# A change to a kernel

A Trainium2 kernel in Tile for eight cores. Each change is traced through the code before it is run; then its result is given, and at the end why.

## The inputs

From the reference program:

~~~python
D_MODEL = 1024
BATCH = 1
SEQ = 1024
DEPTH = 2
GRID_W = 64
CTX_LEN = 256
N_MIXERS = 2
HEAD_DIM = 64
N_HEADS = D_MODEL // HEAD_DIM
A_KV_HEADS = 4
A_GROUPS = N_HEADS // A_KV_HEADS
A_WINDOW = 128
A_BLOCK = 128
A_INNER = N_HEADS * HEAD_DIM
A_KV_DIM = A_KV_HEADS * HEAD_DIM
A_IN_DIM = 2 * A_INNER + 2 * A_KV_DIM
B_KH_MAX = 8
B_KW = 16
B_QW = 16
B_REG_W = 2 * B_KW
B_INNER = N_HEADS * HEAD_DIM
B_IN_DIM = 4 * B_INNER
ROPE_BASE = 10000.0
LN_EPS = 1e-5
NEG_INF = -1e30
DEEPNORM_ALPHA = (2.0 * DEPTH) ** 0.25
DEEPNORM_BETA = (8.0 * DEPTH) ** -0.25
N_LAYERS_A = (DEPTH + 1) // 2
N_LAYERS_B = DEPTH // 2
kernel_name = "hybrid_window_gqa_neighbourhood_diffusion_trunk"
_drawn_inputs = setup_float32
def setup_float32(seed: int = 0) -> dict:
    key = jax.random.key(0)
    ks = jax.random.split(key, 14)
    f32 = jnp.float32
    d = D_MODEL
    return {
        "x": jax.random.normal(ks[0], (BATCH, SEQ, d), f32),
        "c": jax.random.normal(ks[1], (BATCH, d), f32),
        "ctx": jax.random.normal(ks[2], (BATCH, CTX_LEN, d), f32),
        "c_ctx": jax.random.normal(ks[3], (d,), f32),
        "w_ada": jax.random.normal(ks[4], (DEPTH, d, 3 * d), f32) * d ** -0.5,
        "b_ada": 0.01 * jax.random.normal(ks[5], (DEPTH, 3 * d), f32),
        "ln_g": 1.0 + 0.05 * jax.random.normal(ks[6], (DEPTH, d), f32),
        "ln_b": 0.02 * jax.random.normal(ks[7], (DEPTH, d), f32),
        "a_w_in": jax.random.normal(ks[8], (N_LAYERS_A, d, A_IN_DIM), f32) * d ** -0.5,
        "a_w_out": jax.random.normal(ks[9], (N_LAYERS_A, A_INNER, d), f32) * (A_INNER ** -0.5 * DEEPNORM_BETA),
        "a_sink": 0.5 * jax.random.normal(ks[10], (N_LAYERS_A, N_HEADS), f32),
        "b_w_in": jax.random.normal(ks[11], (N_LAYERS_B, d, B_IN_DIM), f32) * d ** -0.5,
        "b_w_out": jax.random.normal(ks[12], (N_LAYERS_B, B_INNER, d), f32) * (B_INNER ** -0.5 * DEEPNORM_BETA),
        "b_rel_bias": 0.5 * jax.random.normal(ks[13], (N_LAYERS_B, N_HEADS, 2 * B_KH_MAX - 1, 2 * B_KW - 1), f32),
    }
def setup_float32(seed=0):
    import zlib
    import numpy as np
    out = dict(_drawn_inputs(seed))
    spreads = {}
    factors = {'b_ada': 8.0, 'a_sink': 34.269, 'b_rel_bias': 4.999, 'ctx': 2.826}
    for name, (base, spread) in spreads.items():
        noise = np.random.default_rng([zlib.crc32(name.encode()), seed]).standard_normal(out[name].shape)
        drawn = base * np.exp(spread * noise) if base else spread * noise
        out[name] = __import__('jax').numpy.asarray(drawn.astype(out[name].dtype))
    for name, factor in factors.items():
        out[name] = (out[name] * factor).astype(out[name].dtype)
    return out
def setup_inputs():
    return {k: jnp.asarray(v).astype(jnp.bfloat16) for k, v in setup_float32(0).items()}
~~~

## The kernel

This version passes the check below. Parts that the changes do not touch are left out, as marked.

~~~python
import math
import ml_dtypes
import numpy as np
import concourse.bass as bass
from concourse.libnrt import get_dma_mask_from_physical, logical_to_physical_core_id
from concourse.replica_groups import CoreAddress
from concourse import mybir
BF = mybir.dt.bfloat16
F32 = mybir.dt.float32
ACT = mybir.ActivationFunctionType
ALU = mybir.AluOpType
NPBF = ml_dtypes.bfloat16
GROUPS = [list(range(8))]
ALPHA = (2.0 * 2) ** 0.25
EPS = 1e-5
CORES = ("core_a", "core_b", "hbm")
CS = (0, 8, 24, 32)
TYPE = (0, 1, 1, 2)
OFF = (0, -8, -16)
NEG = -1e30
def input_shard_spec():
    return {
        "w_ada": (None, None, CORES),
        "b_ada": (None, CORES),
        "b_rel_bias": (None, CORES, None, None),
    }
def rope_tables():
    t = np.arange(1024)
    inv = 10000.0 ** (-np.arange(16) / 16.0)
    ang = np.zeros((64, 1024))
    for d in range(64):
        pos = (t // 64) if d < 32 else (t % 64)
        ang[d] = pos * inv[d % 16]
    ang = np.concatenate([ang, ang], 0)
    return np.cos(ang).astype(NPBF), np.sin(ang).astype(NPBF)
def rope_perm():
    m = np.zeros((128, 128), np.float32)
    for base in range(0, 128, 32):
        for i in range(16):
            m[base + 16 + i, base + i] = -1.0
            m[base + i, base + 16 + i] = 1.0
    return m.astype(NPBF)
def halo_masks():
    kl = np.arange(128)[:, None]
    ql = np.arange(128)[None, :]
    out = np.zeros((2, 128, 2, 128), np.float32)
    out[0, :, 0, :] = kl <= ql
    out[1, :, 1, :] = ql <= kl
    return out.astype(NPBF)
UNITS = ((0, 0, 8, 0, 0), (1, 0, 8, 1, 0), (3, 8, 8, 2, 0), (2, 8, 8, 3, 0), (2, 4, 4, 4, 0), (1, 8, 4, 4, 64))
# ... lines 51 to 66 left out
def ap_of(t, off, dims):
    base = t[:] if not isinstance(t, bass.AP) else t
    return bass.AP(base.tensor, base.offset + off, [list(base.ap[0])] + [list(d) for d in dims])
def kernel(tc, ins, outs):
    nc = tc.nc
    PE, V, S, G = nc.tensor, nc.vector, nc.scalar, nc.gpsimd
    SY = nc.sync
# ... lines 74 to 80 left out
    scr = nc.dram_tensor("scr_bias", (2, 640), BF)
    pid = SY.partition_id()
    kvh = pid // 2
    def ld(out, in_):
        return tc.keep_in_program_order(SY.dma_start(out=out, in_=in_))
    half = pid % 2
    with tc.sbuf_pool(name="sb", bufs=1) as sb, tc.psum_pool(name="ps", bufs=1) as ps:
        with tc.block(schedule_with_timeline_sim=True):
            def mm2(name="mm"):
                return ps.tile([128, 2, 512], F32, name=name, tag="mm", bufs=2)
            def pj(name="pj"):
                return ps.tile([128, 512], F32, name=name, tag="pj", bufs=3)
            def tp(name="tp"):
                return ps.tile([128, 1024], BF, name=name, tag="tp", bufs=1)
            cin = sb.tile([16, 128], BF, name="cin")
            ld(out=cin[0:8, :], in_=ins["c"][0, :].rearrange("(k p) -> k p", p=128))
            ld(out=cin[8:16, :], in_=ins["c_ctx"][:].rearrange("(k p) -> k p", p=128))
            ident = sb.tile([128, 128], BF, name="ident")
            ld(out=ident[:], in_=c_ident[:, :])
            wada = [sb.tile([128, 8, 384], BF, name=f"wada{i}", tag=f"wada{i}") for i in range(2)]
            ld(out=wada[0][:], in_=ins["w_ada"][0].rearrange("(k p) n -> p k n", p=128))
            oth = sb.tile([38, 128], BF, name="oth")
            ld(out=oth[0:6, :], in_=ins["b_ada"].rearrange("l (j p) -> (l j) p", p=128))
            xrt = sb.tile([128, 7, 1024], BF, name="xrt", tag="big1")
            wa = sb.tile([128, 8, 704], BF, name="wa", tag="wa")
            awin = ins["a_w_in"][0].rearrange("(k p) n -> p k n", p=128)
            def ldx(s, src):
                ld(out=xrt[:, s, :], in_=src)
            ld(out=wa[:, :, 0:64], in_=awin[:, :, bass.ds(kvh * 64 + 1024, 64)])
            for s in range(4):
                ldx(s, ins["x"][0, bass.ds(half * 512 + s * 128, 128), :])
            ct = sb.tile([16, 128], F32, name="ct")
            S.activation(ct[:], cin[:], ACT.Tanh, scale=0.5)
            csl = sb.tile([16, 128], BF, name="csl")
# ... lines 115 to 117 left out
            cT = sb.tile([128, 2, 8], BF, name="cT")
# ... lines 119 to 121 left out
            bada = sb.tile([128, 2, 3], F32, name="bada")
            V.tensor_copy(bada[:], cp2[:, 0:6].rearrange("p (l j) -> p l j", l=2))
            ma = [sb.tile([128, 8, 6], F32, name=f"ma{i}") for i in range(2)]
            ml = [sb.tile([128, 3, 2], F32, name=f"ml{i}") for i in range(2)]
            def ada(i):
                mp = pj("mp")
                for j in range(3):
                    for k in range(8):
                        PE.matmul(mp[:, 2 * j:2 * j + 2], wada[i][:, k, 128 * j:128 * j + 128], cT[:, :, k], start=(k == 0), stop=(k == 7))
                V.tensor_tensor(ml[i][:], mp[:, 0:6].rearrange("p (j v) -> p j v", j=3), bada[:, i, :].unsqueeze(2).to_broadcast([128, 3, 2]), ALU.add)
                with tc.collective(replica_groups=GROUPS, shared_outs=[ma[i][:]], sems=1) as cc:
                    inc = cc.remote_dma_broadcast_einops(ma[i][:], ml[i][:].rearrange("p j v -> p (j v)"), remote_sem=cc.sems[0], repeat="R p f -> S p R f")
                    cc.wait_inc(cc.sems[0], inc, acquire=[ma[i][:]])
                m = ma[i][:].rearrange("p r (j v) -> p (r j) v", v=2)
                return [m[:, 8 * j:8 * j + 8, :] for j in range(3)]
# ... lines 137 to 139 left out
            perm = sb.tile([128, 128], BF, name="perm")
            ld(out=perm[:], in_=c_perm[:, :])
            cos = sb.tile([128, 640], BF, name="cos", tag="s_cos")
            sin = sb.tile([128, 640], BF, name="sin", tag="s_sin")
# ... lines 144 to 152 left out
            bz = sb.tile([2, 640], BF, name="bz")
            V.memset(bz[:], 0.0)
            ld(out=bz[:, 64:529], in_=ins["b_rel_bias"][0].rearrange("h a b -> h (a b)"))
            hm = sb.tile([128, 2, 128], BF, name="hm")
            ld(out=hm[:].rearrange("p a n -> p (a n)"), in_=c_halo[bass.ds(half * 128, 128), :])
            sink = sb.tile([128, 4], BF, name="sink")
# ... lines 159 to 162 left out
            woa = sb.tile([128, 8, 1024], BF, name="woa", tag="woa")
            ld(out=woa[:], in_=ins["a_w_out"][0].rearrange("(k p) n -> p k n", p=128))
            def late_loads():
                mask = sb.tile([128, 3, 5, 128], BF, name="mask", tag="s_mask")
                V.tensor_scalar(mask[0:1, 0, 0, 0:1], ml[1][0:1, 0, 0:1], 0.0, None, ALU.mult)
                ld(out=mask[:], in_=c_mask[:, :].rearrange("p (t q n) -> p t q n", t=3, q=5))
                TT = sb.tile([128, 2, 376], BF, name="TT")
# ... lines 170 to 174 left out
                xo = sb.tile([128, 1024], BF, name="xo", tag="s_xo")
                ld(out=xo[0:64, :], in_=ins["x"][0, bass.ds(pid * 64, 64), :])
                ld(out=xo[64:128, :], in_=ins["x"][0, bass.ds(pid * 64 + 512, 64), :])
                co = sb.tile([32, 1024], BF, name="co")
                ld(out=co[0:16, :], in_=ins["ctx"][0, bass.ds(pid * 16, 16), :])
                ld(out=co[16:32, :], in_=ins["ctx"][0, bass.ds(pid * 16 + 128, 16), :])
                wb = sb.tile([128, 8, 512], BF, name="wb")
# ... lines 182 to 184 left out
                wob = sb.tile([128, 8, 1024], BF, name="wob")
# ... lines 186 to 188 left out
            xT = sb.tile([128, 8, 896], BF, name="xT", tag="big2")
            onep = sb.tile([128, 8, 2], F32, name="onep")
            shb = sb.tile([128, 8, 2], BF, name="shb")
            wv = [sb.tile([128, 8, 704], BF, name=f"wv{v}", tag=f"wv{v}") for v in range(2)]
            bq = sb.tile([128, 5, 2], F32, name="bq")
            bqs = sb.tile([128, 5, 2], F32, name="bqs")
            bv = sb.tile([128, 2, 64], F32, name="bv")
            qT = sb.tile([128, 2, 640], BF, name="qT", tag="s_qT")
            kT = sb.tile([128, 896], BF, name="kT", tag="s_kT")
            gs = sb.tile([128, 2, 640], BF, name="gs", tag="s_gs")
            va = sb.tile([128, 7, 65], BF, name="va")
            G.memset(va[:, :, 64:65], 1.0)
            qraw = sb.tile([128, 2, 512], BF, name="qraw", tag="s_qraw")
            kraw = sb.tile([128, 640], BF, name="kraw", tag="s_kraw")
            es = sb.tile([128, 4], F32, name="es")
            pcx = [sb.tile([128, 2, 2, 640], BF, name=f"pc{c}", tag=f"pc{c}") for c in range(2)]
            platt = sb.tile([128, 4, 2, 2, 384], BF, name="platt", tag="pl")
            plat = [platt[:, j] for j in range(4)]
            phl = sb.tile([128, 2, 2, 256], BF, name="phl")
            NX = 162
            oT = sb.tile([128, 8, NX], BF, name="oT", tag="s_oT")
            G.memset(oT[:, :, 160:162], 0.0)
            oTv = oT[:, :, 0:160].rearrange("p s (c n) -> p c s n", c=2)
            EB = sb.tile([128, 5, 2, 4, 128], BF, name="EB", tag="wv1")
            def warm(n, mov):
                w = mm2("warm")
                for _ in range(n):
                    PE.matmul(w[:, 0, :], ident[:], mov, start=True, stop=True)
            def xtr(b, eng, pool=None):
                t = tp("xt") if pool is None else ps.tile([128, 1024], BF, name="xt", tag="pj", bufs=3)
                for k in range(8):
                    PE.transpose(t[:, k * 128:(k + 1) * 128], xrt[:, b, k * 128:(k + 1) * 128], ident[:])
                def ev():
                    dst = xT[:, :, b * 128:(b + 1) * 128]
                    src = t[:].rearrange("p (k n) -> p k n", k=8)
                    if eng is S:
                        S.copy(dst, src)
                    else:
                        V.tensor_copy(dst, src)
                return ev
            def mod0(lo, hi, ks=8):
                for k in range(ks, 8):
                    S.activation(wv[0][:, k, lo:hi], wa[:, k, lo:hi], ACT.Copy, scale=onep[:, k, 0:1])
                for k in range(ks):
                    V.tensor_scalar(wv[0][:, k, lo:hi], wa[:, k, lo:hi], onep[:, k, 0:1], None, ALU.mult)
            def mod1(lo, hi):
                G.tensor_tensor(wv[1][:, :, lo:hi], wa[:, :, lo:hi], onep[:, :, 1:2].to_broadcast([128, 8, hi - lo]), ALU.mult)
            def bias(j0, j1):
                bp = pj("bp")
                for j in range(j0, j1):
                    for k in range(8):
                        PE.matmul(bp[:, 2 * j:2 * j + 2], wa[:, k, 128 * j:128 * j + 128], shb[:, k, :], start=(k == 0), stop=(k == 7))
                V.tensor_copy(bq[:, j0:j1, :], bp[:, 2 * j0:2 * j1].rearrange("p (j v) -> p j v", v=2))
                if j0 > 0:
                    V.tensor_scalar(bqs[:, j0:j1, :], bq[:, j0:j1, :], 0.125 if j0 == 1 else 0.5, None, ALU.mult)
            def bias_v():
                bvp = pj("bvp")
                for v in range(2):
                    for k in range(8):
                        PE.matmul(bvp[:, v * 64:v * 64 + 64], shb[:, k, v:v + 1].to_broadcast([128, 128]), wa[:, k, 640:704], start=(k == 0), stop=(k == 7))
                V.tensor_copy(bv[:], bvp[:, 0:128].rearrange("p (v n) -> p v n", v=2))
            def proj(j, o, n, v):
                p = pj()
                for k in range(8):
                    PE.matmul(p[:, 0:n], wv[v][:, k, 128 * j:128 * j + 128], xT[:, k, o:o + n], start=(k == 0), stop=(k == 7))
                return p
            def rope_mm(raw, n):
                rp = pj("rp")
                PE.matmul(rp[:, 0:n], perm[:], raw, start=True, stop=True)
                return rp
            def rope_dve(dst, raw, rp, co_, n):
                t2 = sb.tile([128, 512], BF, name="t2", tag="t2", bufs=2)
                V.tensor_tensor(t2[:, 0:n], raw, cos[:, co_:co_ + n], ALU.mult)
                t1 = sb.tile([128, 512], BF, name="t1", tag="t1", bufs=2)
                V.tensor_tensor(t1[:, 0:n], rp[:, 0:n], sin[:, co_:co_ + n], ALU.mult)
                V.tensor_tensor(dst, t1[:, 0:n], t2[:, 0:n], ALU.add)
            def vproj(s0, ns, v):
                vp = pj("vp")
                for b in range(ns):
                    for k in range(8):
                        PE.matmul(vp[:, b * 64:b * 64 + 64], xT[:, k, (s0 + b) * 128:(s0 + b + 1) * 128], wv[v][:, k, 640:704], start=(k == 0), stop=(k == 7))
                V.tensor_tensor(va[:, s0:s0 + ns, 0:64], vp[:, 0:ns * 64].rearrange("p (b n) -> p b n", b=ns),
                                bv[:, v:v + 1, :].to_broadcast([128, ns, 64]), ALU.add)
            def qctx(c):
                p = proj(1 + c, 512, 128, 1)
                S.activation(qT[:, c, 512:640], p[:, 0:128], ACT.Identity, bias=bqs[:, 1 + c, 1:2], scale=0.125)
            def gproj(o, n, v, c):
                p = proj(3 + c, o, n, v)
                th = sb.tile([128, 512], BF, name="th", tag="th", bufs=2)
                hb = sb.tile([128, 512], BF, name="hb", tag="hb", bufs=2)
                S.activation(th[:, 0:n], p[:, 0:n], ACT.Tanh, bias=bqs[:, 3 + c, v:v + 1], scale=0.5)
                V.tensor_scalar(hb[:, 0:n], p[:, 0:n], bq[:, 3 + c, v:v + 1], 0.5, ALU.add, ALU.mult)
                V.scalar_tensor_tensor(gs[:, c, o:o + n], th[:, 0:n], 1.0, hb[:, 0:n], ALU.add, ALU.mult)
            def sc(m, col, j, c, q0, n):
                for r in range(2):
                    PE.matmul(m[:, r, col:col + n], kT[64 * r:64 * r + 64, j * 128:j * 128 + 128], qT[64 * r:64 * r + 64, c, q0:q0 + n], start=True, stop=True)
            def sel(ap, upper):
                st = 1 if upper else -1
                G.affine_select(out=ap, in_=ap, compare_op=ALU.is_ge, fill=0.0, base=0, pattern=[[0, 2], [0, 2], [st, 128]], channel_multiplier=-st)
            def s_ctx(kb, c):
                m = mm2()
                sc(m, 0, 4 + kb, c, 0, 512)
                S.activation(pcx[kb][:, c, :, 0:512], m[:], ACT.Exp)
            def s_mid(j, c):
                m = mm2()
                sc(m, 0, j, c, (j - 1) * 128, 384)
                S.activation(plat[j][:, c, :, :], m[:, :, 0:384], ACT.Exp)
            def s_edge(j):
                m = mm2()
                q0 = 0 if j == 0 else 256
                lo = 128 if j == 0 else 0
                for c in range(2):
                    sc(m, c * 256, j, c, q0, 256)
                S.activation(plat[j][:, :, :, lo:lo + 256].transpose([0, 2, 1, 3]), m[:].rearrange("p r (c n) -> p r c n", c=2), ACT.Exp)
            def s_halo():
                m = mm2()
                for c in range(2):
                    sc(m, c * 256, 6, c, 384, 128)
                    sc(m, c * 256 + 128, 6, c, 0, 128)
                S.activation(phl[:].transpose([0, 2, 1, 3]), m[:].rearrange("p r (c n) -> p r c n", c=2), ACT.Exp)
            def s_ctxq():
                m = mm2()
                for kb in range(2):
                    for c in range(2):
                        sc(m, kb * 256 + c * 128, 4 + kb, c, 512, 128)
                for kb in range(2):
                    S.activation(pcx[kb][:, :, :, 512:640].transpose([0, 2, 1, 3]), m[:, :, kb * 256:kb * 256 + 256].rearrange("p r (c n) -> p r c n", c=2), ACT.Exp)
            def masks(j):
                if j > 0:
                    sel(plat[j][:, :, :, 0:128], True)
                if j < 3:
                    sel(plat[j][:, :, :, 256:384], False)
            def pv(b):
                op = pj("op")
                for c in range(2):
                    for r in range(2):
                        terms = [(pcx[kb][:, c, r, b * 128:b * 128 + 128], 4 + kb) for kb in range(2)]
                        if b < 4:
                            for j in range(max(b - 1, 0), min(b + 1, 3) + 1):
                                terms.append((plat[j][:, c, r, (b - j + 1) * 128:(b - j + 2) * 128], j))
                        if b == 3:
                            terms.append((phl[:, c, r, 0:128], 6))
                        if b == 0:
                            terms.append((phl[:, c, r, 128:256], 6))
                        rg = op[:, (c * 2 + r) * 65:(c * 2 + r) * 65 + 65]
                        for i, (lt, vi) in enumerate(terms):
                            PE.matmul(rg, lt, va[:, vi, :], start=(i == 0), stop=(i == len(terms) - 1))
                return op
            def den_o(op, esv):
                den = sb.tile([128, 4], F32, name="den", tag="den", bufs=2)
                o4 = op[:, 0:260].rearrange("p (a n) -> p a n", a=4)
                if esv is not None:
                    V.tensor_tensor(den[:], o4[:, :, 64], esv, ALU.add)
                    V.reciprocal(den[:], den[:])
                else:
                    V.reciprocal(den[:], o4[:, :, 64])
                return o4, den
            def mul_o(od):
                o4, den = od
                on = sb.tile([128, 2, 128], BF, name="on", tag="on", bufs=2)
                V.tensor_tensor(on[:].rearrange("p a (h n) -> p (a h) n", h=2), o4[:, :, 0:64], den[:].unsqueeze(2).to_broadcast([128, 4, 64]), ALU.mult)
                return on
            def tr_o(on):
                t = ps.tile([128, 256], BF, name="ot", tag="mm", bufs=2)
                for a in range(2):
                    PE.transpose(t[:, a * 128:a * 128 + 128], on[:, a, :], ident[:])
                return t
            def writeA(b, t):
                tv = t[:, 0:256]
                if b < 4:
                    V.tensor_tensor(oTv[:, :, 2 * b:2 * b + 2, 0:64], tv.rearrange("p (c s n) -> p c s n", c=2, s=2), gs[:, :, b * 128:b * 128 + 128].rearrange("p c (s n) -> p c s n", s=2), ALU.mult)
                else:
                    V.tensor_tensor(oTv[:, :, :, 64:80], tv.rearrange("p (c s n) -> p c s n", c=2, s=8), gs[:, :, 512:640].rearrange("p c (s n) -> p c s n", s=8), ALU.mult)
            with tc.manual_schedule(engines={mybir.EngineType.PE, mybir.EngineType.Activation, mybir.EngineType.DVE}):
                warm(5, ident[:].unsqueeze(1).to_broadcast([128, 4, 128]))
                ev0 = xtr(0, S)
                ev0()
# ... lines 366 to 370 left out
                ev3()
                V.tensor_scalar(onep[:], scaleA, 1.0, None, ALU.add)
                mod0(0, 128, 5)
                V.tensor_copy(shb[:], shiftA)
                mod1(0, 128)
                mod1(128, 384)
                mod1(384, 704)
                warm(3, xrt[:, 3, 0:512])
                mod0(128, 384)
                bias(0, 1)
# ... lines 381 to 426 left out
                lngb = sb.tile([128, 2, 2, 8], F32, name="lngb")
                V.tensor_copy(lngb[:], cp3[:, 6:38].rearrange("p (a l k) -> p a l k", a=2, l=2))
                lng, lnb = lngb[:, 0], lngb[:, 1]
                g1 = sb.tile([128, 8, 2], F32, name="g1")
                b1 = sb.tile([128, 8, 2], F32, name="b1")
                b1b = sb.tile([128, 8, 2], BF, name="b1b")
                onepB = sb.tile([128, 8, 2], F32, name="onepB")
                V.tensor_scalar(onepB[:], scaleB, 1.0, None, ALU.add)
                V.tensor_tensor(g1[:], onepB[:], lng[:, 0, :].unsqueeze(2).to_broadcast([128, 8, 2]), ALU.mult)
                V.tensor_tensor(b1[:], onepB[:], lnb[:, 0, :].unsqueeze(2).to_broadcast([128, 8, 2]), ALU.mult)
                V.tensor_tensor(b1b[:], b1[:], shiftB, ALU.add)
                gb = sb.tile([128, 8], BF, name="gb")
                V.tensor_copy(gb[:], gateB[:, :, 0])
                lga = sb.tile([128, 2, 8], F32, name="lga")
                V.tensor_scalar(lga[:], lngb[:, :, 0, :], ALPHA, None, ALU.mult)
                bb = sb.tile([128, 4, 2], F32, name="bb")
                bbs = sb.tile([128, 4, 2], F32, name="bbs")
                bvc = sb.tile([128, 128], F32, name="bvc")
                s_edge(0)
                masks(0)
                gproj(512, 128, 1, 0)
                gproj(512, 128, 1, 1)
                s_edge(3)
                masks(3)
                gproj(0, 512, 0, 0)
                qctx(0)
                qctx(1)
                s_halo()
                V.tensor_tensor(phl[:].rearrange("p c r n -> p (c r) n"), phl[:].rearrange("p c r n -> p (c r) n"), hm[:].rearrange("p a n -> p (a n)").unsqueeze(1).to_broadcast([128, 4, 256]), ALU.mult)
                gproj(0, 512, 0, 1)
                s_ctxq()
                op1 = pv(1)
                op2 = pv(2)
                on1 = mul_o(den_o(op1, es[:]))
                t1_ = tr_o(on1)
                op3 = pv(3)
                on2 = mul_o(den_o(op2, es[:]))
                t2_ = tr_o(on2)
                op0 = pv(0)
                d3 = den_o(op3, es[:])
                writeA(1, t1_)
                on3 = mul_o(d3)
                t3_ = tr_o(on3)
                op4 = pv(4)
                d0 = den_o(op0, es[:])
                writeA(2, t2_)
                on0 = mul_o(d0)
                bbp = pj("bbp")
                for j in range(2):
                    for k in range(8):
                        PE.matmul(bbp[:, 2 * j:2 * j + 2], wb[:, k, 128 * j:128 * j + 128], b1b[:, k, :], start=(k == 0), stop=(k == 7))
                t0_ = tr_o(on0)
                d4 = den_o(op4, es[:])
                writeA(3, t3_)
                on4 = mul_o(d4)
                for j in range(2, 4):
                    for k in range(8):
                        PE.matmul(bbp[:, 2 * j:2 * j + 2], wb[:, k, 128 * j:128 * j + 128], b1b[:, k, :], start=(k == 0), stop=(k == 7))
                t4_ = tr_o(on4)
                for k in range(8):
                    PE.matmul(bbp[:, 128:256], b1b[:, k, 1:2].to_broadcast([128, 128]), wb[:, k, 256:384], start=(k == 0), stop=(k == 7))
                wbc = sb.tile([128, 8, 256], BF, name="wbc", tag="wbc")
                for k in range(8):
                    S.activation(wbc[:, k, :], wb[:, k, 128:384], ACT.Copy, scale=g1[:, k, 1:2])
                writeA(0, t0_)
                writeA(4, t4_)
                EBA = sb.tile([128, 5, 2, 3, 128], BF, name="EBA", tag="big1")
                for ty in range(3):
                    for g, r0, nr, u, col in UNITS:
                        f0 = (4 * g - r0 + 7) * 31 + OFF[ty] + 31
                        src = ap_of(TT, f0, [[376, 2], [-31, nr], [-1, 16]])
                        mk = mask[:, ty, u, col:col + 16 * nr].rearrange("p (r c) -> p r c", r=nr).unsqueeze(1).to_broadcast([128, 2, nr, 16])
                        dst = EBA[:, u, :, ty, col:col + 16 * nr].rearrange("p h (r c) -> p h r c", r=nr)
                        G.tensor_tensor(dst, src, mk, ALU.add)
                EBv = EB[:].rearrange("p u h n q -> p (u h) n q")
                EBAv = EBA[:].rearrange("p u h n q -> p (u h) n q")
                S.activation(EBv[:, :, 0:2, :], EBAv[:, :, 0:2, :], ACT.Exp)
                S.activation(EBv[:, :, 3, :], EBAv[:, :, 2, :], ACT.Exp)
                oall = sb.tile([128, 8, NX], BF, name="oall")
                with tc.collective(replica_groups=GROUPS, shared_outs=[oall[:]], sems=1) as cc:
                    inc = cc.remote_dma_broadcast_einops(oall[:], oT[:], remote_sem=cc.sems[0], rearrange="R p S f -> S p R f")
                    cc.wait_inc(cc.sems[0], inc, acquire=[oall[:]])
                gT = sb.tile([128, 8, 80], BF, name="gT")
                G.tensor_copy(gT[:, :, 0:64], gateA[:, :, 0:1].to_broadcast([128, 8, 64]))
                G.tensor_copy(gT[:, :, 64:80], gateA[:, :, 1:2].to_broadcast([128, 8, 16]))
                ones = sb.tile([128, 128], BF, name="ones")
                G.memset(ones[:], 1.0 / 1024.0)
                mhalf = sb.tile([128, 1], F32, name="mhalf")
                G.memset(mhalf[:], -0.5)
                axT = sb.tile([128, 2, 8, 80], BF, name="axT")
# ... lines 517 to 531 left out
                rows = sb.tile([128, 2, 1024], BF, name="rows", tag="s_mask")
                ld(out=rows[:, 0, :], in_=ins["ln_g"][1:2, :].to_broadcast([128, 1024]))
                ld(out=rows[:, 1, :], in_=ins["ln_b"][1:2, :].to_broadcast([128, 1024]))
                grow = sb.tile([128, 1024], BF, name="grow", tag="s_xo")
# ... lines 536 to 541 left out
                z = sb.tile([128, 2, 8, 80], BF, name="z")
                zq = sb.tile([128, 2, 8, 80], BF, name="zq")
                zn = sb.tile([128, 2, 8, 80], BF, name="zn")
                ug = [sb.tile([128, 2, 8, 320], BF, name="ug0", tag="big1"), sb.tile([128, 1, 8, 640], BF, name="ug1", tag="big2")]
                def outp(t, c0, nc_):
                    yp = pj("yp")
                    for c4 in range(nc_):
                        c = c0 + c4
                        for kc in range(8):
                            PE.matmul(yp[:, c4 * 80:c4 * 80 + 80], woa[:, kc, c * 128:c * 128 + 128], oall[:, 2 * (kc // 2) + t, (kc % 2) * 80:(kc % 2) * 80 + 80], start=(kc == 0), stop=(kc == 7))
                    sl = slice(c0, c0 + nc_)
                    V.tensor_tensor(z[:, t, sl, :], yp[:, 0:80 * nc_].rearrange("p (c n) -> p c n", c=nc_), gT[:, sl, :], ALU.mult)
                    V.tensor_tensor(z[:, t, sl, :], z[:, t, sl, :], axT[:, t, sl, :], ALU.add)
                    return lambda: S.activation(zq[:, t, sl, :], z[:, t, sl, :], ACT.Square)
                def stats(t):
                    sa = ps.tile([128, 512], F32, name="sa", tag="tp", bufs=1)
                    for c in range(8):
                        PE.matmul(sa[0:80, 0:1], z[:, t, c, :], ones[:, 0:1], start=(c == 0), stop=(c == 7))
                    mt = sb.tile([80, 4], F32, name=f"mt{t}")
                    V.tensor_copy(mt[:, 0:1], sa[0:80, 0:1])
                    V.tensor_scalar(mt[:, 2:3], mt[:, 0:1], mt[:, 0:1], EPS, ALU.mult, ALU.subtract)
                    sq = pj("sq")
                    for c in range(8):
                        PE.matmul(sq[0:80, 0:1], zq[:, t, c, :], ones[:, 0:1], start=(c == 0), stop=(c == 7))
                    V.tensor_tensor(mt[:, 3:4], sq[0:80, 0:1], mt[:, 2:3], ALU.subtract)
                    rt = sb.tile([80, 1], BF, name=f"rt{t}")
                    G.tensor_tensor(rt[:], mt[:, 3:4], mhalf[0:80, 0:1], ALU.pow)
                    st = pj("st")
                    for c in range(8):
                        PE.matmul(st[:, 0:80], ones[:], z[:, t, c, :], start=(c == 0), stop=(c == 7))
                    mu = sb.tile([128, 80], BF, name=f"mu{t}")
                    S.copy(mu[:], st[:, 0:80])
                    for hf in range(2):
                        sl = slice(4 * hf, 4 * hf + 4)
                        V.tensor_tensor(zn[:, t, sl], z[:, t, sl], mu[:].unsqueeze(1).to_broadcast([128, 4, 80]), ALU.subtract)
                    return rt
                def norm(t, rt):
                    rb = pj("rb")
                    PE.matmul(rb[:, 0:80], rt[:, 0:1].to_broadcast([80, 128]), ident[0:80, 0:80], start=True, stop=True)
                    rstd = sb.tile([128, 80], BF, name=f"rstd{t}")
                    S.copy(rstd[:], rb[:, 0:80])
                    for hf in range(2):
                        sl = slice(4 * hf, 4 * hf + 4)
                        V.tensor_tensor(zn[:, t, sl], zn[:, t, sl], rstd[:].unsqueeze(1).to_broadcast([128, 4, 80]), ALU.mult)
                outp(0, 0, 4)()
                outp(0, 4, 2)()
                outp(0, 6, 2)()
                rt0 = stats(0)
                norm(0, rt0)
                outp(1, 0, 4)()
                outp(1, 4, 4)()
                pieces = [(ug[0][:, 0], zn[:, 0, 0:4]), (ug[0][:, 1], zn[:, 0, 4:8]), (ug[1][:, 0], zn[:, 1])]
                with tc.collective(replica_groups=GROUPS, shared_outs=[ug[0][:], ug[1][:]], sems=3) as cc:
                    incs = []
                    for i, (dst, src) in enumerate(pieces):
                        if i == 2:
                            rt1 = stats(1)
                            warm(4, z[:, 0].rearrange("p c n -> p (c n)")[:, 0:512])
                            norm(1, rt1)
                        incs.append(cc.remote_dma_broadcast_einops(dst, src.rearrange("p c n -> p (c n)"), remote_sem=cc.sems[i], repeat="R p f -> S p R f"))
                    for i, (dst, src) in enumerate(pieces):
                        cc.wait_inc(cc.sems[i], incs[i], acquire=[dst])
                warm(1, z[:, 0].rearrange("p c n -> p (c n)")[:, 0:512])
                def uch(f, k):
                    if f == 0:
                        return ug[0][:, k // 4, :, (k % 4) * 80:(k % 4) * 80 + 80]
                    return ug[1][:, 0, :, k * 80:k * 80 + 80]
                for k in range(8):
                    V.tensor_tensor(wob[:, k, :], wob[:, k, :], grow[:], ALU.mult)
                h1 = sb.tile([128, 8, 2, 64], BF, name="h1", tag="s_oT")
                for c in range(8):
                    G.tensor_scalar(h1[:, c, :, :], zn[:, :, c, 0:64], lga[:, 0, c:c + 1], lga[:, 1, c:c + 1], ALU.mult, ALU.add)
                qB = sb.tile([128, 4, 16, 16], BF, name="qB", tag="s_cos")
                kB = sb.tile([128, 256], BF, name="kB")
                kreg = sb.tile([128, 4, 16, 32], BF, name="kreg", tag="wada0")
                vTB = sb.tile([128, 4, 16, 32], BF, name="vTB", tag="wada1")
                vT = sb.tile([128, 16, 64], BF, name="vT")
                gsB = sb.tile([128, 4, 16, 16], BF, name="gsB", tag="s_sin")
                vreg = sb.tile([128, 18, 2, 65], BF, name="vreg", tag="wa")
                G.memset(vreg[:, :, :, 64:65], 1.0)
                oTB = sb.tile([128, 8, 2, 64], BF, name="oTB", tag="s_qraw")
                pcB = [sb.tile([128, 2, 2, 4, 128], BF, name=f"pcB{c}", tag=f"pc{c}") for c in range(2)]
                PU = sb.tile([128, 4, 2, 4, 128], BF, name="PU", tag="pl")
                PZ = sb.tile([128, 2, 4, 256], BF, name="PZ", tag="wv0")
                G.memset(PZ[:, :, :, 0:64], 0.0)
                G.memset(PZ[:, :, :, 192:256], 0.0)
                def projB(p, f, j, k0, k1):
                    for k in range(k0, k1):
                        PE.matmul(p, wb[:, k, 128 * j:128 * j + 128], uch(f, k)[:, :, 0:64], start=(k == 0), stop=(k == 7))
                def ev_q(p, f):
                    S.activation(qB[:, :, 8 * f:8 * f + 8, :].transpose([0, 2, 1, 3]), p.rearrange("p (r n c) -> p r n c", r=8, n=4), ACT.Identity, scale=0.125, bias=bbs[:, 0, 0:1])
                def ev_k(p, f):
                    for a in range(2):
                        V.tensor_scalar(kreg[:, 2 * a:2 * a + 2, 8 * f:8 * f + 8, :], ap_of(p, CS[2 * a], [[8, 2], [64, 8], [1, 32]]), bb[:, 1, 0:1], None, ALU.add)
                def ev_v(p, f):
                    S.activation(vT[:, 8 * f:8 * f + 8, :].rearrange("p r c -> p (r c)"), p, ACT.Identity, bias=bb[:, 2, 0:1])
                    for a in range(2):
                        G.tensor_copy(vTB[:, 2 * a:2 * a + 2, 8 * f:8 * f + 8, :], ap_of(vT, 512 * f + CS[2 * a], [[8, 2], [64, 8], [1, 32]]))
                def ev_g(p, f):
                    pr = p.rearrange("p (r n c) -> p r n c", r=8, n=4)
                    th = sb.tile([128, 512], BF, name="th", tag="th", bufs=2)
                    S.activation(th[:].rearrange("p (n r c) -> p r n c", n=4, r=8), pr, ACT.Tanh, bias=bbs[:, 3, 0:1], scale=0.5)
                    hb = sb.tile([128, 512], BF, name="hb", tag="hb", bufs=2)
                    V.tensor_scalar(hb[:].rearrange("p (n r c) -> p r n c", n=4, r=8), pr, bb[:, 3, 0:1], 0.5, ALU.add, ALU.mult)
                    return lambda: V.scalar_tensor_tensor(gsB[:, :, 8 * f:8 * f + 8, :].rearrange("p n r c -> p n (r c)"), th[:].rearrange("p (n x) -> p n x", n=4), 1.0, hb[:].rearrange("p (n x) -> p n x", n=4), ALU.add, ALU.mult)
                def ctx_k(f):
                    p = pj("ck")
                    for k in range(8):
                        PE.matmul(p[:, 0:128], wbc[:, k, 0:128], uch(f, k)[:, :, 64:80], start=(k == 0), stop=(k == 7))
                    V.tensor_scalar(kB[:, 128 * f:128 * f + 128], p[:, 0:128], bb[:, 1, 1:2], None, ALU.add)
                ucx = sb.tile([128, 8, 256], BF, name="ucx", tag="s_ucx")
                for hh in range(2):
                    G.tensor_copy(ucx[:, 4 * hh:4 * hh + 4, 0:128].rearrange("p k (r t) -> p k r t", r=8), ug[0][:, hh].rearrange("p r (k t) -> p k r t", k=4)[:, :, :, 64:80])
                G.tensor_copy(ucx[:, :, 128:256].rearrange("p k (r t) -> p k r t", r=8), ug[1][:, 0].rearrange("p r (k t) -> p k r t", k=8)[:, :, :, 64:80])
                def ctx_v(f):
                    vp = pj("vp")
                    for k in range(8):
                        PE.matmul(vp[:, 0:128], ucx[:, k, 128 * f:128 * f + 128], wbc[:, k, 128:256], start=(k == 0), stop=(k == 7))
                    V.tensor_tensor(vreg[:, 16 + f, :, 0:64], vp[:, 0:128].rearrange("p (h n) -> p h n", h=2), bvc[:].rearrange("p (h n) -> p h n", h=2), ALU.add)
                def u_ctx(c, f):
                    m = mm2()
                    for h in range(2):
                        PE.matmul(m[:, h, :], kB[64 * h:64 * h + 64, 128 * c:128 * c + 128], qB[64 * h:64 * h + 64, :, 8 * f:8 * f + 8, :].rearrange("p n r c -> p n (r c)"), start=True, stop=True)
                    S.activation(pcB[c][:, :, f, :, :].rearrange("p h n q -> p h (n q)"), m[:], ACT.Exp)
                def u_reg(u):
                    m = mm2()
                    for g, r0, nr, u_, col in UNITS:
                        if u_ != u:
                            continue
                        for n in range(4):
                            for h in range(2):
                                PE.matmul(m[:, h, n * 128 + col:n * 128 + col + 16 * nr], kreg[64 * h:64 * h + 64, n, 4 * g:4 * g + 4, :].rearrange("p r c -> p (r c)"),
                                          qB[64 * h:64 * h + 64, n, r0:r0 + nr, :].rearrange("p r c -> p (r c)"), start=True, stop=True)
                    if u < 4:
                        dst = PU[:, u].rearrange("p h n q -> p h (n q)")
                        S.activation(dst, m[:], ACT.Exp)
                        return lambda: V.tensor_tensor(dst, dst, EB[:, u].rearrange("p h n q -> p h (n q)"), ALU.mult)
                    dst = PZ[:, :, :, 64:192]
                    S.activation(dst, m[:].rearrange("p h (n q) -> p h n q", n=4), ACT.Exp)
                    return lambda: V.tensor_tensor(dst, dst, EB[:, u], ALU.mult)
                def vtr(g):
                    t = tp("vt")
                    for n in range(4):
                        PE.transpose(t[:, n * 128:n * 128 + 128], vTB[:, n, 4 * g:4 * g + 4, :].rearrange("p r c -> p (r c)"), ident[:])
                    return lambda: V.tensor_copy(vreg[:, 4 * g:4 * g + 4, :, 0:64], t[:, 0:512].rearrange("p (n h d) -> p n h d", n=4, h=2))
                def pvB(a, n0):
                    op = pj("op")
                    for i_, n in enumerate((n0, n0 + 1)):
                        for h in range(2):
                            terms = [(pcB[c][:, h, a, n, :], 16 + c) for c in range(2)]
                            if a == 0:
                                terms = [(PU[:, 0, h, n, :], n), (PU[:, 1, h, n, :], 4 + n), (PZ[:, h, n, 0:128], 8 + n)] + terms
                            else:
                                terms = [(PU[:, 3, h, n, :], 8 + n), (PU[:, 2, h, n, :], 12 + n), (PZ[:, h, n, 128:256], 4 + n)] + terms
                            r = op[:, (i_ * 2 + h) * 65:(i_ * 2 + h) * 65 + 65]
                            for i, (lt, vi) in enumerate(terms):
                                PE.matmul(r, lt, vreg[:, vi, h, :], start=(i == 0), stop=(i == len(terms) - 1))
                    return op
                def writeB(a, n0, t):
                    V.tensor_tensor(oTB[:, :, a, 16 * n0:16 * n0 + 32].rearrange("p s (n c) -> p n s c", n=2), t[:, 0:256].rearrange("p (n s c) -> p n s c", n=2, s=8), gsB[:, n0:n0 + 2, 8 * a:8 * a + 8, :], ALU.mult)
                acc = {1: pj("ak")[:], 0: pj("aq")[:], 2: pj("av")[:], 3: mm2("ag")[:, 0, :]}
                for j in (1, 0, 2, 3):
                    projB(acc[j], 0, j, 0, 4)
                projB(acc[1], 0, 1, 4, 8)
                ev_k(acc[1], 0)
                projB(acc[0], 0, 0, 4, 8)
                ev_q(acc[0], 0)
                projB(acc[2], 0, 2, 4, 8)
                ev_v(acc[2], 0)
                projB(acc[3], 0, 3, 4, 8)
                g0 = ev_g(acc[3], 0)
                m0 = u_reg(0)
                ctx_k(0)
                g0()
                ctx_v(0)
                m0()
                m1 = u_reg(1)
                pk = pj("pk")[:]
                projB(pk, 1, 1, 0, 8)
                ev_k(pk, 1)
                m1()
                u_ctx(0, 0)
                pq = pj("pq")[:]
                projB(pq, 1, 0, 0, 8)
                ev_q(pq, 1)
                vc0 = vtr(0)
                vc0()
                ctx_k(1)
                m2 = u_reg(2)
                pv_ = pj("pv")[:]
                projB(pv_, 1, 2, 0, 4)
                m2()
                m3 = u_reg(3)
                u_ctx(1, 0)
                projB(pv_, 1, 2, 4, 8)
                m3()
                ev_v(pv_, 1)
                u_ctx(0, 1)
                pg = pj("pg")[:]
                projB(pg, 1, 3, 0, 4)
                m4 = u_reg(4)
                projB(pg, 1, 3, 4, 8)
                m4()
                vc1 = vtr(1)
                vc1()
                g1_ = ev_g(pg, 1)
                u_ctx(1, 1)
                ctx_v(1)
                vc2 = vtr(2)
                vc2()
                g1_()
                vc3 = vtr(3)
                vc3()
                op0 = pvB(0, 0)
                op1 = pvB(0, 2)
                on0 = mul_o(den_o(op0, None))
                t0_ = tr_o(on0)
                op2 = pvB(1, 0)
                d1 = den_o(op1, None)
                on1 = mul_o(d1)
                t1_ = tr_o(on1)
                op3 = pvB(1, 2)
                d2 = den_o(op2, None)
                writeB(0, 0, t0_)
                on2 = mul_o(d2)
                t2_ = tr_o(on2)
                d3 = den_o(op3, None)
                writeB(0, 2, t1_)
                on3 = mul_o(d3)
                t3_ = tr_o(on3)
                writeB(1, 0, t2_)
                writeB(1, 2, t3_)
            oallB = sb.tile([128, 8, 128], BF, name="oallB", tag="s_kraw")
            with tc.collective(replica_groups=GROUPS, shared_outs=[oallB[:]], sems=1) as cc:
                inc = cc.remote_dma_broadcast_einops(oallB[:], oTB[:].rearrange("p s t c -> p s (t c)"), remote_sem=cc.sems[0], rearrange="R p S f -> S p R f")
                cc.wait_inc(cc.sems[0], inc, acquire=[oallB[:]])
            with tc.manual_schedule(engines={mybir.EngineType.PE, mybir.EngineType.Activation, mybir.EngineType.DVE}):
                hn = sb.tile([128, 1024], BF, name="hn", tag="s_qT")
                xs = sb.tile([128, 512], BF, name="xs", tag="s_kT")
                tz = sb.tile([128, 512], F32, name="tz", tag="s_ucx")
                st6 = sb.tile([128, 2, 6], F32, name="st6")
                mv = sb.tile([128, 4], F32, name="mv")
# ... lines 784 to 800 left out
        hg = sb.tile([128, 2, 8, 512], BF, name="hg", tag="woa")
        V.tensor_tensor(hn[:, 512:1024], xs[:], rows[:, 1, 512:1024], ALU.add)
        with tc.collective(replica_groups=GROUPS, shared_outs=[hg[:]], sems=4) as cc:
            for arm in tc.SwitchCoreId([mybir.EngineType.Pool], n=128):
# ... lines 805 to 811 left out
                if r == 0:
                    for g in range(2):
                        for hf in range(2):
                            cc.wait_inc(cc.sems[2 * g + hf], sum(m.bit_count() for m in masks[4 * g:4 * g + 4]), acquire=[hg[:, hf, 4 * g:4 * g + 4, :]])
        ov = outs[0][0].rearrange("(t r p) (h n) -> t h p r n", t=2, r=8, h=2)
        with tc.If(pid == 0):
# ... lines 818 to 822 left out
~~~

## The check

Each version is built for the chip and then run in the instruction-level simulator with its race detector on. The run must end, and the outputs must be finite and agree with the reference within bounds. A version can fail by a data race, a semaphore race, a deadlock, NaN or inf, wrong values, a read of memory that it has not written, or a refusal by the build. The simulator fills memory that was never written with NaN and refuses most reads of bytes that still belong to an earlier tile. Tile gives a tile its slot at its first write; tiles of one tag take their slots in the order in which the code first writes them, while other ready work may be reordered; a deadlock over slots is found when the kernel is built.

## Change 1, to the kernel above

~~~diff
--- before.py
+++ after.py
@@ -272,13 +272,16 @@
             def qctx(c):
                 p = proj(1 + c, 512, 128, 1)
                 S.activation(qT[:, c, 512:640], p[:, 0:128], ACT.Identity, bias=bqs[:, 1 + c, 1:2], scale=0.125)
-            def gproj(o, n, v, c):
+            def gproj(o, n, v, c, later=False):
                 p = proj(3 + c, o, n, v)
                 th = sb.tile([128, 512], BF, name="th", tag="th", bufs=2)
                 hb = sb.tile([128, 512], BF, name="hb", tag="hb", bufs=2)
                 S.activation(th[:, 0:n], p[:, 0:n], ACT.Tanh, bias=bqs[:, 3 + c, v:v + 1], scale=0.5)
                 V.tensor_scalar(hb[:, 0:n], p[:, 0:n], bq[:, 3 + c, v:v + 1], 0.5, ALU.add, ALU.mult)
-                V.scalar_tensor_tensor(gs[:, c, o:o + n], th[:, 0:n], 1.0, hb[:, 0:n], ALU.add, ALU.mult)
+                fin = lambda: V.scalar_tensor_tensor(gs[:, c, o:o + n], th[:, 0:n], 1.0, hb[:, 0:n], ALU.add, ALU.mult)
+                if later:
+                    return fin
+                fin()
             def sc(m, col, j, c, q0, n):
                 for r in range(2):
                     PE.matmul(m[:, r, col:col + n], kT[64 * r:64 * r + 64, j * 128:j * 128 + 128], qT[64 * r:64 * r + 64, c, q0:q0 + n], start=True, stop=True)
@@ -348,8 +351,10 @@
                 on = sb.tile([128, 2, 128], BF, name="on", tag="on", bufs=2)
                 V.tensor_tensor(on[:].rearrange("p a (h n) -> p (a h) n", h=2), o4[:, :, 0:64], den[:].unsqueeze(2).to_broadcast([128, 4, 64]), ALU.mult)
                 return on
+            ntr = [0]
             def tr_o(on):
-                t = ps.tile([128, 256], BF, name="ot", tag="mm", bufs=2)
+                ntr[0] += 1
+                t = tp("ot") if ntr[0] % 3 == 1 else ps.tile([128, 256], BF, name="ot", tag="mm", bufs=2)
                 for a in range(2):
                     PE.transpose(t[:, a * 128:a * 128 + 128], on[:, a, :], ident[:])
                 return t
@@ -453,29 +458,30 @@
                 qctx(1)
                 s_halo()
                 V.tensor_tensor(phl[:].rearrange("p c r n -> p (c r) n"), phl[:].rearrange("p c r n -> p (c r) n"), hm[:].rearrange("p a n -> p (a n)").unsqueeze(1).to_broadcast([128, 4, 256]), ALU.mult)
-                gproj(0, 512, 0, 1)
                 s_ctxq()
                 op1 = pv(1)
+                on1 = mul_o(den_o(op1, es[:]))
                 op2 = pv(2)
-                on1 = mul_o(den_o(op1, es[:]))
+                on2 = mul_o(den_o(op2, es[:]))
+                gfin = gproj(0, 512, 0, 1, True)
                 t1_ = tr_o(on1)
+                t2_ = tr_o(on2)
                 op3 = pv(3)
-                on2 = mul_o(den_o(op2, es[:]))
-                t2_ = tr_o(on2)
+                d3 = den_o(op3, es[:])
+                gfin()
+                on3 = mul_o(d3)
                 op0 = pv(0)
-                d3 = den_o(op3, es[:])
+                t3_ = tr_o(on3)
+                d0 = den_o(op0, es[:])
                 writeA(1, t1_)
-                on3 = mul_o(d3)
-                t3_ = tr_o(on3)
+                on0 = mul_o(d0)
                 op4 = pv(4)
-                d0 = den_o(op0, es[:])
-                writeA(2, t2_)
-                on0 = mul_o(d0)
                 bbp = pj("bbp")
                 for j in range(2):
                     for k in range(8):
                         PE.matmul(bbp[:, 2 * j:2 * j + 2], wb[:, k, 128 * j:128 * j + 128], b1b[:, k, :], start=(k == 0), stop=(k == 7))
                 t0_ = tr_o(on0)
+                writeA(2, t2_)
                 d4 = den_o(op4, es[:])
                 writeA(3, t3_)
                 on4 = mul_o(d4)
@@ -587,27 +593,38 @@
                 outp(0, 4, 2)()
                 outp(0, 6, 2)()
                 rt0 = stats(0)
+                warm(2, z[:, 0].rearrange("p c n -> p (c n)")[:, 0:512])
                 norm(0, rt0)
                 outp(1, 0, 4)()
                 outp(1, 4, 4)()
                 pieces = [(ug[0][:, 0], zn[:, 0, 0:4]), (ug[0][:, 1], zn[:, 0, 4:8]), (ug[1][:, 0], zn[:, 1])]
                 with tc.collective(replica_groups=GROUPS, shared_outs=[ug[0][:], ug[1][:]], sems=3) as cc:
                     incs = []
-                    for i, (dst, src) in enumerate(pieces):
-                        if i == 2:
-                            rt1 = stats(1)
-                            warm(4, z[:, 0].rearrange("p c n -> p (c n)")[:, 0:512])
-                            norm(1, rt1)
+                    def bc(i):
+                        dst, src = pieces[i]
                         incs.append(cc.remote_dma_broadcast_einops(dst, src.rearrange("p c n -> p (c n)"), remote_sem=cc.sems[i], repeat="R p f -> S p R f"))
-                    for i, (dst, src) in enumerate(pieces):
-                        cc.wait_inc(cc.sems[i], incs[i], acquire=[dst])
-                warm(1, z[:, 0].rearrange("p c n -> p (c n)")[:, 0:512])
-                def uch(f, k):
-                    if f == 0:
-                        return ug[0][:, k // 4, :, (k % 4) * 80:(k % 4) * 80 + 80]
-                    return ug[1][:, 0, :, k * 80:k * 80 + 80]
-                for k in range(8):
-                    V.tensor_tensor(wob[:, k, :], wob[:, k, :], grow[:], ALU.mult)
+                    def uch(f, k):
+                        if f == 0:
+                            return ug[0][:, k // 4, :, (k % 4) * 80:(k % 4) * 80 + 80]
+                        return ug[1][:, 0, :, k * 80:k * 80 + 80]
+                    def projB(p, f, j, k0, k1):
+                        for k in range(k0, k1):
+                            PE.matmul(p, wb[:, k, 128 * j:128 * j + 128], uch(f, k)[:, :, 0:64], start=(k == 0), stop=(k == 7))
+                    bc(0)
+                    bc(1)
+                    rt1 = stats(1)
+                    warm(2, z[:, 0].rearrange("p c n -> p (c n)")[:, 0:512])
+                    cc.wait_inc(cc.sems[0], incs[0], acquire=[pieces[0][0]])
+                    acc = {1: mm2("ak")[:, 0, :]}
+                    projB(acc[1], 0, 1, 0, 4)
+                    norm(1, rt1)
+                    bc(2)
+                    cc.wait_inc(cc.sems[1], incs[1], acquire=[pieces[1][0]])
+                    cc.wait_inc(cc.sems[2], incs[2], acquire=[pieces[2][0]])
+                def fold(k0, k1):
+                    for k in range(k0, k1):
+                        V.tensor_tensor(wob[:, k, :], wob[:, k, :], grow[:], ALU.mult)
+                fold(0, 4)
                 h1 = sb.tile([128, 8, 2, 64], BF, name="h1", tag="s_oT")
                 for c in range(8):
                     G.tensor_scalar(h1[:, c, :, :], zn[:, :, c, 0:64], lga[:, 0, c:c + 1], lga[:, 1, c:c + 1], ALU.mult, ALU.add)
@@ -625,9 +642,6 @@
                 PZ = sb.tile([128, 2, 4, 256], BF, name="PZ", tag="wv0")
                 G.memset(PZ[:, :, :, 0:64], 0.0)
                 G.memset(PZ[:, :, :, 192:256], 0.0)
-                def projB(p, f, j, k0, k1):
-                    for k in range(k0, k1):
-                        PE.matmul(p, wb[:, k, 128 * j:128 * j + 128], uch(f, k)[:, :, 0:64], start=(k == 0), stop=(k == 7))
                 def ev_q(p, f):
                     S.activation(qB[:, :, 8 * f:8 * f + 8, :].transpose([0, 2, 1, 3]), p.rearrange("p (r n c) -> p r n c", r=8, n=4), ACT.Identity, scale=0.125, bias=bbs[:, 0, 0:1])
                 def ev_k(p, f):
@@ -699,8 +713,8 @@
                     return op
                 def writeB(a, n0, t):
                     V.tensor_tensor(oTB[:, :, a, 16 * n0:16 * n0 + 32].rearrange("p s (n c) -> p n s c", n=2), t[:, 0:256].rearrange("p (n s c) -> p n s c", n=2, s=8), gsB[:, n0:n0 + 2, 8 * a:8 * a + 8, :], ALU.mult)
-                acc = {1: pj("ak")[:], 0: pj("aq")[:], 2: pj("av")[:], 3: mm2("ag")[:, 0, :]}
-                for j in (1, 0, 2, 3):
+                acc.update({0: pj("aq")[:], 2: pj("av")[:], 3: pj("ag")[:]})
+                for j in (0, 2, 3):
                     projB(acc[j], 0, j, 0, 4)
                 projB(acc[1], 0, 1, 4, 8)
                 ev_k(acc[1], 0)
@@ -720,6 +734,7 @@
                 projB(pk, 1, 1, 0, 8)
                 ev_k(pk, 1)
                 m1()
+                fold(4, 5)
                 u_ctx(0, 0)
                 pq = pj("pq")[:]
                 projB(pq, 1, 0, 0, 8)
@@ -727,14 +742,19 @@
                 vc0 = vtr(0)
                 vc0()
                 ctx_k(1)
+                fold(5, 6)
                 m2 = u_reg(2)
+                vc1 = vtr(1)
+                vc1()
                 pv_ = pj("pv")[:]
                 projB(pv_, 1, 2, 0, 4)
                 m2()
+                fold(6, 7)
                 m3 = u_reg(3)
                 u_ctx(1, 0)
                 projB(pv_, 1, 2, 4, 8)
                 m3()
+                fold(7, 8)
                 ev_v(pv_, 1)
                 u_ctx(0, 1)
                 pg = pj("pg")[:]
@@ -742,8 +762,6 @@
                 m4 = u_reg(4)
                 projB(pg, 1, 3, 4, 8)
                 m4()
-                vc1 = vtr(1)
-                vc1()
                 g1_ = ev_g(pg, 1)
                 u_ctx(1, 1)
                 ctx_v(1)
~~~

### Trace

**Step 1. The diff, hunk by hunk.**
- `gproj` gains `later`. The final `scalar_tensor_tensor` into `gs` can be returned as a lambda. Tags `th`, `hb`, `pj`.
- `tr_o` counts its calls; calls 1, 4, 7 take `tp` (bufs=1), the others `mm`.
- Attention A tail: `gproj(0,512,0,1)` moves after `pv(2)`; `mul_o`, `tr_o`, `writeA` move. Tags `pj`(3), `den`, `on`, `mm`, `tp`.
- A `warm(2)` appears before `norm(0)`.
- The ug collective: `stats(1)`, an early wait on `sems[0]`, half of `acc[1]` in an `mm` tile, `norm(1)`, `bc(2)`, then waits 1 and 2. `warm(4)` becomes `warm(2)`; the trailing `warm(1)` is dropped.
- The `wob` fold is split into 0–4, 4–5, 5–6, 6–7, 7–8.
- `projB` moves up. `acc[3]` goes from `mm` to `pj`, `acc[1]` from `pj` to `mm`.
- `vtr(1)`/`vc1` move to just after `u_reg(2)`.

**Step 2. Is `gs` complete before it is read?** `gfin` writes `gs[:, 1, 0:512]`. The first reader is `writeA(1, t1_)`, which reads `gs[:, :, 128:256]`. DVE trace order is on1, on2, hb, d3, gfin, on3, d0, writeA(1). DVE is held in program order by `manual_schedule`, and Tile tracks the read after write. `th` and `hb` have two slots, and no further gproj allocates between this call and `gfin`. The default path calls `fin()` at once, and the lambda's names are locals of that call, so nothing is rebound.

**Step 3. Can the `pj` rotation lock in attention A?** Allocations run op1, op2, p (gproj), op3, op0, op4, bbp over three slots.
- op3 takes op1's slot, whose last reader is on1, first on DVE.
- op0 takes op2's slot, last read by on2, which needs only pv(2).
- op4 takes p's slot, last read by tanh on ScalarE and hb on DVE, both needing only the gproj matmuls.
- bbp takes op3's slot, last read by on3. DVE reaches on3 after d3 and gfin, and those need pv(3) and the tanh; both come earlier.

Every release waits only on PE work earlier than the waiter.

**Step 4. `on`, `den`, `mm` and `tp` there.**
- on3 needs `tr_o(on1)` done and on0 needs `tr_o(on2)`; on PE both come before pv(3). on4 needs `tr_o(on3)`, which precedes pv(4).
- den for d3 reuses op1's den, freed by on1. d0 reuses op2's, freed by on2. d4 reuses d3's, freed by on3, earlier on DVE.
- t1_ goes to `tp` (call 1), t2_ and t3_ to `mm`, t0_ to `tp` (call 4), t4_ to `mm`.
- t0_ on PE waits for writeA(1). DVE reaches that after d0, and d0 needs pv(0), which PE issues before t3_. No cycle.
- t2_ and t3_ take the slots of s_halo and s_ctxq, freed by ScalarE exps that precede the gproj tanh. t4_ takes t2_'s slot, freed by writeA(2), placed before d4.
- The later `tp` user `sa` waits for writeA(0, t0_), earlier on DVE.

Tile users in the left-out lines before t1_ cannot be seen; they stand earlier in program order.

**Step 5. Is a `tp` tile a legal `ot`?** It is [128,1024] bf16, 2048 bytes, one bank. Transposes write columns 0–255, and `writeA` and `writeB` slice `t[:, 0:256]`. bf16 in and bf16 out matches what the Trainium skill's PSUM page says of transposes: they write the input dtype. The columns are contiguous and of even count, so the page's pairing rule puts every element at its own address. Unwritten columns 256–1023 are not read.

Stage B makes calls 6 to 9: mm, tp, mm, mm. Call 7 follows vtr(3), evacuated by vc3 before op0's den. Call 9 takes call 6's slot, freed by writeB(0,0), which DVE runs before on2. That closes as well.

**Step 6. Can the early wait on `sems[0]` hang the eight cores?** Each core's `bc(0)` and `bc(1)` depend on `zn[:, 0]`, finished by norm(0), and on nothing after the wait. The wait on `sems[0]` needs only all cores' `bc(0)`. If Pool runs the wait before `pow` for rt1, it still ends, because the other cores' `bc(0)` needs no rt1. PE then runs projB k=0..3, next `rb`; DVE finishes `zn[:, 1]`; `bc(2)` leaves; waits 1 and 2 follow. No core needs another's piece 2 in order to send its own. Three sems, one increment kind each: index i is used in `bc(i)` and `wait_inc(cc.sems[i], incs[i])`. `incs` is appended in order 0, 1, 2, and incs[0] exists before its wait.

**Step 7. Is what is read early what has been acquired?** `uch(0, k)` for k=0..3 is `ug[0][:, 0, :, ...]` since k//4 = 0; columns run to 3*80+64 = 304 of 320. The acquire names `pieces[0][0] = ug[0][:, 0]`, the same bytes. `ug[0][:, 1]`, still arriving, holds other bytes, and k=4..7 is read only after wait 1. The new thing is a read inside the open `with`; the printed code shows no rule on that, and the hg collective's exit is no guide. The acquire is the ordering named in the code, so the read rests on it.

Is `wb` ready? Its last printed earlier use is the `wbc` scaling; any in-place change is in left-out lines before the collective.

**Step 8. Source buffers.** `bc(2)` reads `zn[:, 1]` after norm(1) in trace order. `bc(0)` and `bc(1)` read `zn[:, 0]`, which nothing rewrites. Both added `warm` calls read `z[:, 0]` columns 0–511 of 640, written by outp(0, ...).

**Step 9. `acc` banks.** `acc[1]` is `mm2("ak")[:, 0, :]`, one bank, held until ev_k. The next mm user is u_reg(0), which has the other slot; u_reg(1) takes ak's slot after ev_k. `aq`, `av`, `ag` fill all three `pj`, after sq, st and rb have been evacuated by DVE and ScalarE. ctx_k(0) then takes aq's slot (ev_q), ctx_v(0) av's (ev_v), pk ag's (tanh and hb), all emitted earlier. The group on ak stays open while others start, but in separate banks, so `first_mm` clears nothing of it; the Trainium skill's PSUM page confines the clear to the bank.

`ev_k` uses `ap_of(p, CS[2*a], [[8,2],[64,8],[1,32]])` on an AP, which `isinstance` handles, keeping its offset and partition step. Largest index: 24+8+448+31 = 511, inside bank 0 of the tile.

**Step 10. `vtr(1)` early.** It reads `vTB[:, n, 4:8]`, written by ev_v(acc[2], 0), rows 0–7, much earlier. The `tp` slot is freed by vc0. `vc1` writes `vreg[:, 4:8, :, 0:64]`, read by pvB later. ev_v(pv_, 1) writes rows 8–15, which are disjoint.

**Step 11. Fold coverage.** Ranges 0–3, 4, 5, 6, 7 fold each k once. `wob`'s consumer is in left-out lines after the `oallB` collective; `grow` shares tag `s_xo` with no later printed tile. Order is kept on DVE.

**Step 12. Weighing.** No slot cycle, uncovered read or missing fold was found. The riskiest access is projB on `ug[0][:, 0]` inside the collective, closed by `cc.wait_inc(cc.sems[0], incs[0], acquire=[pieces[0][0]])`. Residual doubt lies in builder behaviour for that read and in left-out lines. The forecast is a pass.

Verdict before the run: it passes the check (chance of passing: 85 in 100).

### Result

The version passed the check.

## Why change 1 passed

A near version deadlocked:

~~~text
concourse.bass_interp.DeadlockException: Deadlock detected!
Tile ot_813 (needed by I-814, InstMatmult from kernel.py::359) is waiting for a slot of tag 'tp' of pool 'ps' (bufs=1); all of that tag's slots are held by ot_810.
If the tiles on a line above must be live at the same time, raise bufs= for their tag or give some of them another tag.
Core 0, ins I-815, InstMatmult from kernel.py::359 deadlocked waiting for instruction I-814, InstMatmult from kernel.py::359 to start in instruction I-815
Core 0, ins I-817, InstMatmult from kernel.py::338 deadlocked waiting for instruction I-815, InstMatmult from kernel.py::359 to start in instruction I-817
[cut]
~~~

From that version to this one:

~~~diff
--- before.py
+++ after.py
@@ -338,7 +338,5 @@
                             PE.matmul(rg, lt, va[:, vi, :], start=(i == 0), stop=(i == len(terms) - 1))
                 return op
-            nden = [0]
             def den_o(op, esv):
-                nden[0] += 1
                 den = sb.tile([128, 4], F32, name="den", tag="den", bufs=2)
                 o4 = op[:, 0:260].rearrange("p (a n) -> p a n", a=4)
@@ -354,6 +352,8 @@
                 V.tensor_tensor(on[:].rearrange("p a (h n) -> p (a h) n", h=2), o4[:, :, 0:64], den[:].unsqueeze(2).to_broadcast([128, 4, 64]), ALU.mult)
                 return on
+            ntr = [0]
             def tr_o(on):
-                t = ps.tile([128, 256], BF, name="ot", tag="mm" if nden[0] % 2 else "tp", bufs=2 if nden[0] % 2 else 1)
+                ntr[0] += 1
+                t = tp("ot") if ntr[0] % 3 == 1 else ps.tile([128, 256], BF, name="ot", tag="mm", bufs=2)
                 for a in range(2):
                     PE.transpose(t[:, a * 128:a * 128 + 128], on[:, a, :], ident[:])
~~~

The most fragile place is the single slot of tag `tp`. `t1_ = tr_o(on1)` and `t2_ = tr_o(on2)` now stand together on the in-order PE queue, while the release of `t1_`, `writeA(1, t1_)`, stands on DVE behind `d3 = den_o(op3, es[:])`, which needs `pv(3)`, a PE block after `t2_`. So `t1_` and `t2_` must be live together. The line `t = tp("ot") if ntr[0] % 3 == 1 else ...` puts call 1 in `tp` and calls 2 and 3 in the two `mm` slots; `tp` returns at call 4, where `writeA(1, t1_)` waits only on PE work already issued.

The near version chose by `nden[0] % 2`. Both `den_o` calls precede both `tr_o` calls, so the count is 2 at each and both tiles take `tp` with one slot. The message fits: `ot_813` waits for the slot held by `ot_810`, and a matmul from `kernel.py::338`, the `pv` line, waits behind the transposes. DVE waits for that matmul before it can free the slot. The printed part of the message does not name DVE; that part of the ring follows from the order of the calls in the code, which `tc.manual_schedule` keeps on DVE. The rule, in-order queues plus a slot held until its last reader, comes from the code and the message.

On a chip. No chip run of this version is shown, and a pass in the simulator leaves that open.

The trace in hindsight. The forecast was right. Step 4 decided it: it numbered the `tr_o` calls and found that `t0_` waits for `writeA(1)`, which needs nothing later on PE than `pv(0)`, issued before `t3_`. Step 5 carried the count through calls 6 to 9 (mm, tp, mm, mm), and the recount agrees.

Step 6 is false in "If Pool runs the wait before `pow`": by default `cc.wait_inc` executes nothing and holds no engine; later accesses to the acquired buffer wait. Its conclusion stands, since a peer's `bc(0)` reads only what `norm(0)` has finished and needs nothing that stands after the wait.

That rule also settles the doubt of step 7 about reading inside the open `with`. Steps 4, 7 and 11 rested in part on left-out lines; the pass settles those doubts for the simulator.

To carry over. When a change regroups transposes and alternates their PSUM tags by a counter, evaluate the counter at each call, and check that a one-slot tag's last reader needs no PE work issued after the next user of that slot.
